# Two-layer sequence model: state-space layer, retention layer, final norm

A Trainium2 kernel in Tile, and a series of changes to it. Each change is traced through the code, then its result is given.

`Layer0` projects the input per group through split-precision matmuls (`mm3`), runs 32 chunked scan visits, and normalises each group's `yT` tiles, which go to the DRAM tiles `ysp`. `OutProj` reads those blocks back for a projection, `Layer1` runs four retention heads into `osp`, and a second `OutProj` feeds `Final`, which adds the residual and applies the last norm. `merge` interleaves generators by the key (steps done + offset) / weight, and this fixes the order in which the code writes its instructions. Tile derives all semaphores from the tile accesses and reuses the `bufs` slots of each tag. While `Layer0.run` is inside `manual_schedule`, PE also keeps the written order.

## The inputs

The reference program's inputs, by name, type and shape:

~~~text
x: float32 [1, 1024, 1024]
positions: int32 [1, 1024]
l0_norm: float32 [1024]
l0_w_in: float32 [1024, 6176]
l0_conv_w: float32 [4, 4096]
l0_conv_b: float32 [4096]
l0_dt_bias: float32 [32]
l0_a_log: float32 [32]
l0_d_skip: float32 [32]
l0_gnorm: float32 [2048]
l0_w_out: float32 [2048, 1024]
l1_norm: float32 [1024]
l1_w_in: float32 [1024, 6144]
l1_gnorm: float32 [2048]
l1_w_out: float32 [2048, 1024]
l2_norm: float32 [1024]
l2_w_in: float32 [1024, 3664]
l2_idx_knorm: float32 [64]
l2_w_out: float32 [1024, 1024]
l3_norm: float32 [1024]
l3_w_in: float32 [1024, 6176]
l3_conv_w: float32 [4, 4096]
l3_conv_b: float32 [4096]
l3_dt_bias: float32 [32]
l3_a_log: float32 [32]
l3_d_skip: float32 [32]
l3_gnorm: float32 [2048]
l3_w_out: float32 [2048, 1024]
final_norm: float32 [1024]
~~~

## The kernel

This version passes the check below. Parts that the changes do not touch are left out, as marked.

~~~python
import math
from contextlib import ExitStack
from fractions import Fraction
import numpy as np
import concourse.bacc as bacc
import concourse.bass as bass
import concourse.tile as tile
from concourse import mybir
from concourse.bass_utils import run_bass_kernel_spmd
F32 = mybir.dt.float32
F32R = mybir.dt.float32r
I32 = mybir.dt.int32
AF = mybir.ActivationFunctionType
ALU = mybir.AluOpType
PSUM = bass.MemoryType.PSUM
DRAM = bass.MemoryType.DRAM
P = 128
T = 1024
D = 1024
KT = D // P
NC = T // P
HALF = 512
EPS = 1e-6
SSD_G = 8
SSD_H = 32
SSD_HD = 64
RH = 4
DV = 512
MAGIC = 12582912.0
RSQRT_SEED = float(0x5F3759DF)
VO = dict(n0=0, gn0=8, n1=24, gn1=32, fn=48, dsk=56, cw=72, dtb=232, alog=264)
NV = 296
CO = dict(ident=0, tri=128, rowq=256, rowk=288, inv=320)
NCONST = 321
SCRATCH = 1024
LINE = 2048
XS = 1152
PAD = 1952
RPAD = 2016
def two_pi_parts(bits, count):
    rest = Fraction(884279719003555, 140737488355328) + Fraction(
        2 * 0x11A62633145C07, 2 ** 106
    ) + Fraction(2 * 0x0, 1)
    parts = []
    for _ in range(count):
        e = 0
        while Fraction(2) ** e > rest:
            e -= 1
        while Fraction(2) ** (e + 1) <= rest:
            e += 1
        q = Fraction(2) ** (e - bits + 1)
        part = (rest // q) * q
        parts.append(part)
        rest -= part
    return parts
class Ctx:
    pass
def merge(*seqs):
    gens = [[iter(q[0]), q[1], 0, q[2] if len(q) > 2 else 0.5] for q in seqs]
    while gens:
        gens.sort(key=lambda e: (e[2] + e[3]) / e[1])
        e = gens[0]
        try:
            next(e[0])
            e[2] += 1
        except StopIteration:
            gens.pop(0)
def take(gen, n):
    for _ in range(n):
        if next(gen, StopIteration) is StopIteration:
            return
        yield
def urgent(tc, gen):
    while True:
        with tc.high_priority():
            if next(gen, StopIteration) is StopIteration:
                return
        yield
def chain(*gens):
    for g in gens:
        yield from g
def drain(gen):
    for _ in gen:
        pass
def split(nc, hi, lo, src):
    nc.scalar.copy(hi, src)
    nc.vector.tensor_tensor(lo, src, hi.bitcast(F32), ALU.subtract)
class WStream:
    def __init__(self, nc, cx, srcs, ahead, name, pools=None):
        self.nc, self.cx, self.srcs, self.ahead, self.name = nc, cx, srcs, ahead, name
        self.pools = pools or [(cx.gp, 2)]
        self.ring = [pl for pl, n in self.pools for _ in range(n)]
        self.ready, self.next = [], 0
    def prep(self):
# ... lines 95 to 98 left out
        raw = self.cx.gp.tile([P, 1024], F32, tag="raw", bufs=self.cx.rawb, name=f"{self.name}r{i}")
# ... lines 100 to 102 left out
        hi = pool.tile([P, 1024], F32R, tag="whi", bufs=n, name=f"{self.name}h{i}")
        lo = pool.tile([P, 1024], F32R, tag="wlo", bufs=n, name=f"{self.name}l{i}")
        split(nc, hi, lo, raw)
        self.ready.append((hi, lo))
        self.next += 1
    def get(self):
        while len(self.ready) < 1 + self.ahead and self.next < len(self.srcs):
            self.prep()
        return self.ready.pop(0)
def mm3(nc, ps, ahi, alo, bhi, blo, first, last):
    nc.tensor.matmul(ps, ahi, bhi, start=first, stop=False)
    nc.tensor.matmul(ps, ahi, blo, start=False, stop=False)
    nc.tensor.matmul(ps, alo, bhi, start=False, stop=last)
class Layer0:
    def __init__(self, tc, cx):
        self.tc, self.cx, nc = tc, cx, tc.nc
        self.nc = nc
        con = cx.con
        self.es = ExitStack()
        self.ps = self.es.enter_context(tc.tile_pool(name="ps0", bufs=1, space=PSUM))
        self.sb = self.es.enter_context(tc.tile_pool(name="sb0", bufs=1, side="right"))
        self.ident = con[:, CO["ident"] : CO["ident"] + P]
        self.ones, self.ones_r = cx.ones, cx.ones_r
        self.tri = con[:, CO["tri"] : CO["tri"] + P]
        idx = {}
        for g in range(SSD_G):
            for j in range(2):
                idx[("z", g, j)] = 2 * g + j
                idx[("x", g, j)] = 16 + 2 * g + j
            idx[("B", g)] = 32 + g
            idx[("C", g)] = 40 + g
        self.steps = [[("B", 0), ("C", 0), ("x", 0, 0), ("x", 0, 1)]]
        for g in range(SSD_G):
            nxt = [("B", g + 1), ("C", g + 1), ("x", g + 1, 0), ("x", g + 1, 1)] if g + 1 < SSD_G else []
            self.steps.append(nxt + [("z", g, 0), ("z", g, 1)])
        seq = [s for st in self.steps for s in st]
        self.ws = WStream(nc, cx, [cx.w0[idx[s]] for s in seq], 1, "w0")
        self.S = [dict() for _ in range(SSD_G)]
        self.rstd = self.tile([P, T], "rstd", 1, "rstd0")
        self.dt_ps, self.first_banks = {}, []
    def tile(self, shape, tag, bufs, name):
        return self.sb.tile(shape, F32, tag=tag, bufs=bufs, name=name)
    def xtile(self, name):
        return self.cx.xs.tile([P, XS], F32, tag="xs", bufs=8, name=name)
    def load_x(self):
        nc, cx = self.nc, self.cx
        self.xr = [self.tile([P, T], "yT", 4, f"xr{k}") for k in range(4)]
        for i in range(2):
            t = self.tile([P, 2, T], "acb", 2, f"xr{4 + 2 * i}")
            self.xr += [t[:, 0, :], t[:, 1, :]]
        self.hh = [cx.act.tile([P, T], F32R, tag="act", bufs=16, name=f"hh{k}") for k in range(KT)]
        self.hl = [cx.act.tile([P, T], F32R, tag="act", bufs=16, name=f"hl{k}") for k in range(KT)]
    def split_x(self, h):
        nc, cx = self.nc, self.cx
        sl = slice(h * HALF, (h + 1) * HALF)
        if h == 0:
            self.wdt = self.tile([P, KT * SSD_H], "xdt", 2, "wdt")
            nc.scalar.dma_start(self.wdt, cx.wdt)
        for k in range(KT):
            nc.sync.dma_start(self.xr[k][:, sl], cx.xT[k][:, sl])
            if h == 0 and k == 3:
                self.ws.prep()
            if h == 0 and k == 7:
                nc.sync.dma_start(cx.con, cx.con_src)
                self.ws.prep()
        if h == 0:
            for k in range(KT):
                gain = cx.vec[:, VO["n0"] + k : VO["n0"] + k + 1]
                ws = slice(k * SSD_H, (k + 1) * SSD_H)
                nc.vector.tensor_scalar(self.wdt[:, ws], self.wdt[:, ws], gain, None, ALU.mult)
        for k in range(KT):
            xs = self.xr[k][:, sl]
            gain = cx.vec[:, VO["n0"] + k : VO["n0"] + k + 1]
            nc.scalar.activation(self.hh[k][:, sl], xs, AF.Copy, scale=gain)
            nc.vector.scalar_tensor_tensor(
                self.hl[k][:, sl], xs, gain, self.hh[k][:, sl].bitcast(F32), ALU.mult, ALU.subtract
            )
    def squares(self, h):
        nc, cx = self.nc, self.cx
        sl = slice(h * HALF, (h + 1) * HALF)
        for k in range(KT):
            nc.scalar.activation(self.xr[k][:, sl], self.xr[k][:, sl], AF.Square)
        n = KT
        while n > 1:
            n //= 2
            for k in range(n):
                eng = nc.vector if h and k % 2 == 0 else nc.gpsimd
                eng.tensor_tensor(self.xr[k][:, sl], self.xr[k][:, sl], self.xr[k + n][:, sl], ALU.add)
    def stats(self, h):
        nc, cx = self.nc, self.cx
        sl = slice(h * HALF, (h + 1) * HALF)
        pst = self.ps.tile([P, HALF], F32, tag="pst", bufs=1, name=f"st{h}")
        nc.tensor.matmul(pst, self.ones, self.xr[0][:, sl], start=True, stop=True)
        nc.scalar.activation(self.rstd[:, sl], pst, AF.Ln, scale=1.0 / D, bias=cx.eps)
        nc.scalar.activation(self.rstd[:, sl], self.rstd[:, sl], AF.Exp, scale=-0.5)
    def project(self, w, h, name):
        pt = self.first_banks.pop(0) if self.first_banks else self.cx.mm_tile(name)
        sl = slice(h * HALF, (h + 1) * HALF)
        for k in range(KT):
            ks = slice(k * P, (k + 1) * P)
            mm3(self.nc, pt, w[0][:, ks], w[1][:, ks], self.hh[k][:, sl], self.hl[k][:, sl], k == 0, k == KT - 1)
        return pt
    def dt_project(self, h):
        nc = self.nc
        sl = slice(h * HALF, (h + 1) * HALF)
        pt = self.dt_ps[h] = self.ps.tile([P, HALF], F32, tag="py", bufs=2, name=f"dt{h}")
        for k in range(KT):
            q = k % 4
            nc.tensor.matmul(
                pt[32 * q : 32 * q + 32], self.wdt[:, k * SSD_H : (k + 1) * SSD_H], self.xr[k][:, sl],
                start=k < 4, stop=k >= 4,
            )
    def decay(self):
        nc, cx, vec, ident = self.nc, self.cx, self.cx.vec, self.ident
        W = NC * SSD_H
        dtP = self.tile([P, T], "eab", 2, "dtP")
        for h in range(2):
            sl = slice(h * HALF, (h + 1) * HALF)
            nc.vector.tensor_tensor(dtP[:, sl], self.dt_ps[h], self.rstd[:, sl], ALU.mult)
        pre = self.tile([P, NC, SSD_H], "tof", 2, "dtpre")
        for h in range(2):
            pt = cx.mm_tile(f"dtt{h}")
            for c in range(4):
                nc.tensor.transpose(
                    pt[:, c * P : (c + 1) * P], dtP[:, h * HALF + c * P : h * HALF + (c + 1) * P], ident
                )
            nc.vector.tensor_reduce(
                pre[:, 4 * h : 4 * h + 4, :], pt.rearrange("p (c q h) -> p c h q", c=4, q=4),
                mybir.AxisListType.X, ALU.add,
            )
        nc.vector.tensor_tensor(
            pre, pre, vec[:, None, VO["dtb"] : VO["dtb"] + SSD_H].to_broadcast([P, NC, SSD_H]), ALU.add
        )
        pt = pre.rearrange("p c h -> p (c h)")
        small = lambda nm: self.tile([P, W], nm, 1, nm)
        temp = lambda tag, nm: self.tile([P, W], tag, 2, nm)
# ... lines 239 to 241 left out
        nc.vector.tensor_scalar(dt, pt, 0.0, None, ALU.max)
        nc.scalar.activation(e, e, AF.Exp, scale=-1.0)
        nc.vector.tensor_scalar(u, e, 1.0, None, ALU.add)
        nc.scalar.activation(l, u, AF.Ln)
# ... lines 246 to 250 left out
        nc.vector.tensor_tensor(dt, dt, l, ALU.add)
        ea = vec[:, VO["alog"] : VO["alog"] + SSD_H]
        nc.scalar.activation(ea, ea, AF.Exp)
        nc.vector.scalar_tensor_tensor(
# ... lines 255 to 257 left out
        yield
        pc = cx.mm_tile("pcum")
        nc.tensor.matmul(pc[:, :W], self.tri, a, start=True, stop=True)
        pw = cx.mm_tile("ptot")
        nc.tensor.matmul(pw[:, :W], self.ones, a, start=True, stop=True)
        self.acum, self.cdb, self.wde, self.dth = small("acum"), small("cdb"), small("wde"), small("dth")
        nc.vector.tensor_copy(self.acum, pc[:, :W])
# ... lines 265 to 271 left out
        acT = self.tile([P, 2 * P], "tof", 2, "acT")
# ... lines 273 to 275 left out
        acd = cx.dram.tile([NC * SSD_H, P], F32, name="acd")
# ... lines 277 to 281 left out
        self.mask4 = self.tile([P, P], "mask4", 1, "mask4")
        nc.vector.tensor_scalar(self.mask4, self.tri, 0.25, None, ALU.mult)
        yield
    def conv_unit(self, s):
# ... lines 286 to 298 left out
        acc = self.tile([P, T], "acc", 2, f"acc{ci}")
# ... lines 300 to 307 left out
    def z_unit(self, s):
# ... lines 309 to 311 left out
        w = self.tile([P, T], "w", 2, f"w{g}_{j}")
        for h in range(2):
            pt = self.project(ws, h, f"z{g}_{j}_{h}")
            sl = slice(h * HALF, (h + 1) * HALF)
            th = self.tile([P, HALF], "th", 1, f"tz{g}{j}{h}")
# ... lines 317 to 320 left out
        self.S[g][("z", j)] = w
    def units(self, lst):
        for s in lst:
            if s[0] == "z":
                yield from self.z_unit(s)
            else:
                yield from self.conv_unit(s)
    def load_decay(self, g, q):
        nc, st = self.nc, self.S[g]
        tensor, off = self.acd
        acb = st["acb", q] = self.tile([P, 4, 4, P], "acb", 2, f"acb{g}_{q}")
        nc.sync.dma_start(
            acb.rearrange("p c h l -> p c (h l)"),
            bass.AP(
                tensor=tensor, offset=off + (q * 4 * SSD_H + g * 4) * P,
                ap=[[0, P], [SSD_H * P, 4], [1, 4 * P]],
            ),
        )
    def front_pe(self, g, v):
        nc, st, ident = self.nc, self.S[g], self.ident
        BT, CT, X = st[("B",)], st[("C",)], [st[("x", 0)], st[("x", 1)]]
        pa = self.ps.tile([P, 2, 512], F32, tag="pa", bufs=1, name=f"pa{g}_{v}")
        for i in range(2):
            cs = slice((2 * v + i) * P, (2 * v + i + 1) * P)
            for j in range(2):
                nc.tensor.transpose(pa[:, i, j * P : (j + 1) * P], X[j][:, cs], ident)
            nc.tensor.transpose(pa[:, i, 2 * P : 3 * P], BT[:, cs], ident)
            nc.tensor.matmul(pa[:, i, 3 * P :], BT[:, cs], CT[:, cs], start=True, stop=True)
        return pa
    def front(self, g, v, pa):
# ... lines 351 to 358 left out
        bn = self.tile([P, 2, P], "bn", 2, f"bn{g}_{v}")
        cp = nc.scalar.copy(bn[:, :n, :], pa[:, :n, 2 * P : 3 * P])
        xde = self.tile([P, 2, 256], "xde", 2, f"xde{g}_{v}")
        nc.vector.tensor_tensor(hv(xde, n), hv(pa, n), bc(self.wde, n), ALU.mult)
        xdt = self.tile([P, 2, 256], "xdt", 2, f"xdt{g}_{v}")
        nc.vector.tensor_tensor(hv(xdt, 2), hv(pa, 2), bc(self.dth, 2), ALU.mult)
        cbm = self.tile([P, 2, P], "cbm", 2, f"cbm{g}_{v}")
# ... lines 366 to 369 left out
        ce = self.tile([P, 2, 4, P], "eab", 2, f"ce{g}_{v}")
# ... lines 371 to 387 left out
    def visit(self, k):
# ... lines 389 to 395 left out
        if v == 0:
            self.S[g]["yT"] = [self.tile([P, T], "yT", 4, f"yT{g}_{j}") for j in range(2)]
# ... lines 398 to 404 left out
        pst = self.ps.tile([P, 2, 256], F32, tag="pst", bufs=1, name=f"pst{g}_{v}")
# ... lines 406 to 408 left out
        for i, c in enumerate(chunks):
# ... lines 410 to 412 left out
            s2 = self.tile([P, 256], "S", 3, f"S{g}_{c}")
            if state is None:
                nc.vector.tensor_copy(s2, pst[:, i, :])
            else:
                col = c * SSD_H + g * 4
                cd = self.cdb[:, col : col + 4].unsqueeze(2).to_broadcast([P, 4, 64])
                nc.gpsimd.tensor_tensor(hv(s2), hv(state), cd, ALU.mult)
                nc.vector.tensor_tensor(s2, s2, pst[:, i, :], ALU.add)
            state = s2
        st["state"] = state
        pa = self.front_pe(*nx) if nx else None
        py = self.ps.tile([P, 2, 2, P], F32, tag="py", bufs=2, name=f"py{g}_{v}")
        for i, c in enumerate(chunks):
            s = before[c]
            for j in range(2):
                out = [py[64 * hh : 64 * hh + 64, j, i, :] for hh in range(2)]
                for hh in range(2):
                    h = 2 * j + hh
                    nc.tensor.matmul(
                        out[hh], xdt[:, i, h * 64 : (h + 1) * 64], m[:, i, h, :], start=True, stop=s is None
                    )
                if s is not None:
                    for hh in range(2):
                        h = 2 * j + hh
                        nc.tensor.matmul(
                            out[hh], s[:, h * 64 : (h + 1) * 64], ce[:, i, h, :], start=False, stop=True
                        )
        cs = slice(2 * v * P, (2 * v + 2) * P)
        for j in range(2):
            nc.vector.scalar_tensor_tensor(
                yT[j][:, cs], X[j][:, cs], self.dsk2[:, 2 * g + j : 2 * g + j + 1],
                py[:, j].rearrange("p c l -> p (c l)"), ALU.mult, ALU.add,
            )
        self.fr = self.front(*nx, pa) if nx else None
    def visits(self):
        for k in range(SSD_G * NC // 2):
            self.visit(k)
            yield
    def norm(self, g, lo, hi):
        nc, cx, st = self.nc, self.cx, self.S[g]
        yT, n, sl = st["yT"], hi - lo, slice(lo, hi)
        for j in range(2):
            nc.vector.tensor_tensor(yT[j][:, sl], yT[j][:, sl], st[("z", j)][:, sl], ALU.mult)
        yield
        sq = [self.tile([P, T], "acc", 2, f"nsq{g}_{j}_{lo}") for j in range(2)]
        for j in range(2):
            nc.scalar.activation(sq[j][:, :n], yT[j][:, sl], AF.Square)
        nc.gpsimd.tensor_tensor(sq[0][:, :n], sq[0][:, :n], sq[1][:, :n], ALU.add)
        yield
        rs = sq[1]
        for b in range(n // HALF):
            bs = slice(b * HALF, (b + 1) * HALF)
            pn = cx.mm_tile(f"pn{g}_{lo}_{b}")
            nc.tensor.matmul(pn, self.ones, sq[0][:, bs], start=True, stop=True)
            nc.scalar.activation(rs[:, bs], pn, AF.Ln, scale=1.0 / 256, bias=cx.eps4)
        nc.scalar.activation(rs[:, :n], rs[:, :n], AF.Exp, scale=-0.5)
        for j in range(2):
            gcol = VO["gn0"] + 2 * g + j
            nc.vector.scalar_tensor_tensor(
                yT[j][:, sl], yT[j][:, sl], cx.vec[:, gcol : gcol + 1], rs[:, :n], ALU.mult, ALU.mult
            )
            nc.sync.dma_start(cx.ysp[2 * g + j][:, sl], yT[j][:, sl])
        yield
    def run(self, tail, start):
# ... lines 477 to 480 left out
        self.squares(0)
        first, second = self.units([("B", 0)]), self.units([("C", 0)])
        fb = self.ps.tile([P, 2, 512], F32, tag="pa", bufs=1, name="fb")
        self.first_banks = [fb[:, 0, :], fb[:, 1, :]]
# ... lines 485 to 494 left out
        drain(second)
        vs = self.visits()
        with self.tc.manual_schedule(engines={mybir.EngineType.PE}):
            u = chain(self.units(self.steps[0][2:]), self.units(self.steps[1]))
            dec = self.decay()
            for n in (2, 5, 1):
                drain(take(u, n))
                next(dec)
            drain(dec)
            for q in range(2):
                self.load_decay(0, q)
            drain(take(u, 3))
            self.fr = self.front(0, 0, self.front_pe(0, 0))
            for _ in range(2):
                drain(take(u, 2))
                drain(take(vs, 1))
            u = chain(u, self.units(self.steps[2]))
            for _ in range(2):
                drain(take(u, 2))
                drain(take(vs, 1))
            merge((self.norm(0, 0, T), 4, 1.0), (u, 9), (take(vs, 4), 4, 1.0))
            for g in range(2, SSD_G - 1):
                merge((self.norm(g - 1, 0, T), 4, 1.0), (self.units(self.steps[g + 1]), 12), (take(vs, 4), 4, 1.0))
            g = SSD_G - 1
            start()
            merge((self.norm(g - 1, 0, T), 4), (self.units(self.steps[g + 1]), 4), (take(vs, 2), 2, 1.0))
            nm = self.norm(g, 0, HALF)
            with self.tc.high_priority():
                drain(take(nm, 2))
            drain(take(tail, 2))
            with self.tc.high_priority():
                drain(nm)
            drain(take(vs, 1))
            drain(take(tail, 2))
            drain(vs)
            drain(take(tail, 1))
        merge((self.norm(g, HALF, T), 3), (tail, 1))
        self.es.close()
class OutProj:
    def __init__(self, tc, cx, wsrc, ysrc, name, slots, early, raw, evac, lead=1):
        self.raw = raw
        self.tc, self.cx, self.nc = tc, cx, tc.nc
        self.seq = [(0, d, i) for i in range(2) for d in range(lead)]
        self.seq += [(0, d, i) for d in range(lead, KT) for i in range(2)]
        self.seq += [(1, d, i) for d in range(KT) for i in range(2)]
        self.ws = WStream(tc.nc, cx, [wsrc[d][i] for _, d, i in self.seq], 1, name)
        self.ysrc, self.name, self.slots, self.early, self.evac = ysrc, name, slots, early, evac
        self.ys = {}
    def load(self, h, i, slots=None, raw=None):
        nc, cx = self.nc, self.cx
        if (h, i) in self.ys:
            return
        hs, ls = slots or [self.slots(i)] * 2
        rs = raw or self.raw(h)
        raw = rs[0].tile([P, 2, HALF], F32, tag=rs[1], bufs=rs[2], name=f"{self.name}yr{h}_{i}")
        for j in range(2):
            nc.sync.dma_start(raw[:, j, :], self.ysrc[2 * i + j][:, h * HALF : (h + 1) * HALF])
        hi = hs[0].tile([P, 2, HALF], F32R, tag=hs[1], bufs=hs[2], name=f"{self.name}yh{h}_{i}")
        lo = ls[0].tile([P, 2, HALF], F32R, tag=ls[1], bufs=ls[2], name=f"{self.name}yl{h}_{i}")
        split(nc, hi, lo, raw)
        self.ys[h, i] = (hi, lo)
    def gen(self):
        nc, cx = self.nc, self.cx
        pts = {}
        for h, d, i in self.seq:
            if i == 0:
                pts[d] = cx.mm_tile(f"{self.name}p{h}_{d}")
            pt = pts[d]
            w = self.ws.get()
            for kk in range(8):
                k = 8 * i + kk
                if kk % 2 == 0:
                    for a in range(k // 2, min(k // 2 + 2, 8)):
                        if h or a < 7 or k == 14:
                            self.load(h, a)
                hi, lo = self.ys[h, k // 2]
                ks = slice(kk * P, (kk + 1) * P)
                mm3(nc, pt, w[0][:, ks], w[1][:, ks], hi[:, k % 2, :], lo[:, k % 2, :], k == 0, k == 15)
            if i == 1:
                self.evac(h, d, pt)
                a = d - (KT - 1 - len(self.early))
                if h == 0 and 0 <= a < len(self.early):
                    self.load(1, a, self.early[a])
            yield
class Rope:
    def __init__(self, tc, cx, sb, tmp):
        self.nc, self.cx, self.tmp = tc.nc, cx, tmp
        self.cos = sb.tile([P, T], F32, name="cosT")
        self.sin = sb.tile([P, T], F32, name="sinT")
    def half(self, h):
        nc, cx = self.nc, self.cx
        sl = slice(h * HALF, (h + 1) * HALF)
        t1, t2 = [self.tmp.tile([P, 2, HALF], F32, tag="yraw", bufs=3, name=f"rp{i}_{h}") for i in range(2)]
        ang, na, nb, r = t1[:, 0, :], t1[:, 1, :], t2[:, 0, :], t2[:, 1, :]
# ... lines 589 to 606 left out
        for n, i in order:
            step(n, c[i] if n is na else c[i] + c[i + 1], src)
            src = r
            if i == 2:
                yield
        lim = 3.1415925
        nc.vector.tensor_scalar(r, r, lim, -lim, ALU.min, ALU.max)
        nc.scalar.activation(self.sin[:, sl], r, AF.Sin)
        nc.scalar.activation(r, r, AF.Abs)
        nc.scalar.activation(self.cos[:, sl], r, AF.Sin, scale=-1.0, bias=cx.halfpi)
        yield
class Layer1:
    def __init__(self, tc, cx):
        self.tc, self.cx, self.nc = tc, cx, tc.nc
        self.ident = cx.con[:, CO["ident"] : CO["ident"] + P]
        self.ones = cx.ones
        self.tri = cx.con[:, CO["tri"] : CO["tri"] + P]
        self.h, self.acc = {}, {}
    def take_h(self, h, d, pt):
        nc, cx = self.nc, self.cx
        sl = slice(h * HALF, (h + 1) * HALF)
        res = cx.tp.tile([P, HALF], F32, tag="res", bufs=2, name=f"res{h}_{d}")
# ... lines 629 to 633 left out
        ht = pool.tile([P, 2, HALF], F32R, tag=tag, bufs=bufs, name=f"h1_{h}_{d}")
# ... lines 635 to 637 left out
        sq = cx.tp.tile([P, HALF], F32, tag="sq", bufs=2, name=f"hsq{h}_{d}")
# ... lines 639 to 660 left out
    def start(self):
        tc, cx = self.tc, self.cx
        self.es = ExitStack()
        self.ps = self.es.enter_context(tc.tile_pool(name="psL", bufs=1, space=PSUM))
        self.sb = self.es.enter_context(tc.tile_pool(name="sbL", bufs=1, reuse_waits="tile"))
        self.es.enter_context(tc.tile_pool(name="spad", bufs=1)).tile([P, 48], F32, name="spad")
        self.gB = self.es.enter_context(tc.tile_pool(name="gB", bufs=1, reuse_waits="tile"))
        seq = []
        for h in range(RH):
            seq += [cx.w1qk[4 * h + i] for i in range(4)]
            seq += [cx.w1g[4 * h + i] for i in range(4)]
            seq += [cx.w1v[4 * h + i] for i in range(4)]
        self.ws = WStream(self.nc, cx, seq, 1, "w1", [(cx.gp, 2), (self.gB, 3)])
    def tile(self, shape, tag, bufs, name, dt=F32):
        return self.sb.tile(shape, dt, tag=tag, bufs=bufs, name=name)
    def qk_unit(self, hd, which, dst):
        nc = self.nc
        w = [self.ws.get(), self.ws.get()]
        for h in range(2):
# ... lines 680 to 690 left out
            o = self.cx.xs.tile([P, 2, HALF], F32, tag="xs", bufs=8, name=f"{which}r{hd}_{h}")
            cos, sin = self.rope.cos[:, sl], self.rope.sin[:, sl]
            for j in range(2):
                t1 = self.cx.tp.tile([P, HALF], F32, tag="res", bufs=2, name=f"rt{which}{hd}{h}{j}")
# ... lines 695 to 698 left out
            yield
    def block(self, ws, t, name):
        pt = self.cx.mm_tile(name)
        h, i = divmod(t, 4)
        ts = slice(i * P, (i + 1) * P)
        for k in range(KT):
            ht = self.h[h, k]
            w = ws[k // 2]
            ns = slice((k % 2) * HALF, (k % 2 + 1) * HALF)
            mm3(self.nc, pt, ht[:, 0, ts], ht[:, 1, ts], w[0][:, ns], w[1][:, ns], k == 0, k == KT - 1)
            if k == 3:
                yield None
        yield pt
    def head(self, hd, tail=None):
        nc, cx = self.nc, self.cx
        Q, K, G, V = [], [], [], {}
# ... lines 715 to 717 left out
        for t in range(NC):
            for pt in self.block(ws, t, f"g{hd}_{t}"):
                if pt is not None:
                    sg = self.tile([P, DV], "sg", 9, f"sg{hd}_{t}")
# ... lines 722 to 725 left out
        def v_block(t):
            for pt in self.block(ws, t, f"v{hd}_{t}"):
                if pt is not None:
                    vh = self.tile([P, DV], "vh", 2, f"vh{hd}_{t}", F32R)
                    vl = self.tile([P, DV], "vl", 2, f"vl{hd}_{t}", F32R)
                    r = self.rnat[:, t : t + 1]
                    nc.scalar.activation(vh, pt, AF.Copy, scale=r)
                    nc.vector.scalar_tensor_tensor(vl, pt, r, vh.bitcast(F32), ALU.mult, ALU.subtract)
                    V[t] = (vh, vl)
                yield
# ... lines 736 to 749 left out
    def front(self, hd, c, Q, K):
# ... lines 751 to 755 left out
        pk = self.ps.tile([P, 512], F32, tag="pk", bufs=1, name=f"pk{hd}_{c}")
# ... lines 757 to 762 left out
        if c < NC - 1:
            kh = self.tile([P, 256], "kh", 2, f"kh{hd}_{c}", F32R)
            kl = self.tile([P, 256], "kl", 2, f"kl{hd}_{c}", F32R)
# ... lines 766 to 768 left out
        sc = self.tile([P, P], "sc", 2, f"sc{hd}_{c}")
        nc.vector.scalar_tensor_tensor(sc, pk[:, 256:384], rowk, self.tri, ALU.mult, ALU.mult)
        sh = self.tile([P, P], "sh", 2, f"sh{hd}_{c}", F32R)
        sl = self.tile([P, P], "sl", 2, f"sl{hd}_{c}", F32R)
        split(nc, sh, sl, sc)
        qs = None
        if c:
            qh = self.tile([P, 2, P], "qh", 2, f"qh{hd}_{c}", F32R)
            ql = self.tile([P, 2, P], "ql", 2, f"ql{hd}_{c}", F32R)
# ... lines 778 to 780 left out
    def back(self, hd, c, fr, V, G, st):
# ... lines 782 to 785 left out
        po = self.ps.tile([P, DV], F32, tag="po", bufs=1, name=f"po{hd}_{c}")
# ... lines 787 to 791 left out
        if c < NC - 1:
            pS = self.ps.tile([P, 2, DV], F32, tag="S", bufs=1, name=f"pS{hd}_{c}")
# ... lines 794 to 798 left out
            sh = self.tile([P, 2, DV], "Sh", 1, f"Sh{hd}_{c}", F32R)
            sl = self.tile([P, 2, DV], "Sl", 1, f"Sl{hd}_{c}", F32R)
            if c == 0:
                sf = st["f"] = self.tile([P, 2, DV], "Sf", 1, f"Sf{hd}")
# ... lines 803 to 808 left out
        o2 = self.tile([P, DV], "o2", 2, f"o2_{hd}_{c}")
        one = lambda n, dt=F32: self.tile([P, 1], n, 2, f"{n}{hd}_{c}", dt)
# ... lines 811 to 821 left out
        pr = self.ps.tile([P, 4, P], F32, tag="pr", bufs=1, name=f"pr{hd}_{c}")
        for i in range(4):
            nc.tensor.transpose(pr[:, i, :], o2[:, i * P : (i + 1) * P], self.ident)
        oT = self.tile([P, 4, P], "oT", 2, f"oT{hd}_{c}")
        gn = cx.vec[:, VO["gn1"] + 4 * hd : VO["gn1"] + 4 * hd + 4]
        nc.vector.tensor_tensor(oT, pr, gn.unsqueeze(2).to_broadcast([P, 4, P]), ALU.mult)
        for i in range(4):
            nc.sync.dma_start(cx.osp[4 * hd + i][:, c * P : (c + 1) * P], oT[:, i, :])
class Final:
    def __init__(self, tc, cx, sb, outT):
        self.nc, self.cx, self.sb, self.outT = tc.nc, cx, sb, outT
        self.acc, self.keep, self.last = {}, {}, {}
        self.ones = cx.ones
    def evac(self, h, d, pt):
        nc, cx = self.nc, self.cx
        sl = slice(h * HALF, (h + 1) * HALF)
        r = self.sb.tile([P, HALF], F32, tag="sg", bufs=9, name=f"h2_{h}_{d}")
        nc.sync.dma_start(r, cx.h1d[d][:, sl])
        nc.vector.tensor_tensor(r, r, pt, ALU.add)
        self.keep[h, d] = r
        sq = cx.tp.tile([P, HALF], F32, tag="sq", bufs=2, name=f"fsq{h}_{d}")
        nc.scalar.activation(sq, r, AF.Square)
        gain = cx.vec[:, VO["fn"] + d : VO["fn"] + d + 1]
        nc.scalar.activation(r, r, AF.Copy, scale=gain)
        if h and d == KT - 2:
            self.cx.tc.keep_in_program_order(
                nc.scalar.preload_act_table_set("natural_log_exp_and_others")
            )
        if d == KT - 1:
            self.last[h] = sq
            return
        if d:
            nc.vector.tensor_tensor(sq, sq, self.acc[h], ALU.add)
        self.acc[h] = sq
    def norm(self, h):
        nc, cx = self.nc, self.cx
        sl = slice(h * HALF, (h + 1) * HALF)
        pst = cx.mm_tile(f"fst{h}")
        nc.tensor.matmul(pst, self.ones, self.acc[h], start=True, stop=False)
        nc.tensor.matmul(pst, self.ones, self.last[h], start=False, stop=True)
        rs = cx.tp.tile([P, HALF], F32, tag="res", bufs=2, name=f"frs{h}")
        nc.scalar.activation(rs, pst, AF.Ln, scale=1.0 / D, bias=cx.eps)
        nc.scalar.activation(rs, rs, AF.Exp, scale=-0.5)
        for k in range(KT):
            r = self.keep[h, k]
            nc.vector.tensor_tensor(r, r, rs, ALU.mult)
            (nc.sync if k % 2 else nc.scalar).dma_start(self.outT[k][:, sl], r)
def body(tc, aps):
    nc = tc.nc
    cx = Ctx()
    cx.tc = tc
    cx.xT, cx.w0, cx.pos = aps["xT"], aps["w0"], aps["pos"]
    cx.wdt = aps["wdt"]
    cx.w1qk, cx.w1g, cx.w1v = aps["w1qk"], aps["w1g"], aps["w1v"]
    with ExitStack() as es:
        cpool = es.enter_context(tc.tile_pool(name="cpool", bufs=1))
        cx.gp = es.enter_context(tc.tile_pool(name="gp", bufs=1))
        cx.dram = es.enter_context(tc.tile_pool(name="dram", bufs=1, space=DRAM))
        cx.mm = es.enter_context(tc.tile_pool(name="mm", bufs=1, space=PSUM))
        cx.mm_tile = lambda name: cx.mm.tile([P, HALF], F32, tag="mm", bufs=3, name=name)
        cx.tp = es.enter_context(tc.tile_pool(name="tp", bufs=1))
        cx.rawb = 2
        cx.vec = cpool.tile([P, NV], F32, name="vec")
        cx.con = cpool.tile([P, NCONST], F32, name="con")
        nc.sync.dma_start(cx.vec, aps["vec"])
        cx.con_src = aps["con"]
        cx.ones_r = cpool.tile([P, P], F32R, name="ones_r")
        cx.ones = cx.ones_r.bitcast(F32)
        nc.gpsimd.memset(cx.ones, 1.0)
        cst = cpool.tile([P, 3], F32, name="cst")
        cpool.tile([P, PAD // 4], F32, name="pad")
        for i, (nm, v) in enumerate((("eps", EPS), ("eps4", 4 * EPS), ("halfpi", math.pi / 2))):
            nc.gpsimd.memset(cst[:, i : i + 1], v)
            setattr(cx, nm, cst[:, i : i + 1])
        cx.ysp = [cx.dram.tile([P, T], F32, name=f"ysp{k}") for k in range(16)]
        cx.osp = [cx.dram.tile([P, T], F32, name=f"osp{k}") for k in range(16)]
        cx.h1d = [cx.dram.tile([P, T], F32, name=f"h1d{k}") for k in range(KT)]
        rpad = es.enter_context(tc.tile_pool(name="rpad", bufs=1, side="right"))
        rpad.tile([P, RPAD // 4], F32, name="rpad")
        cx.xs = es.enter_context(tc.tile_pool(name="xs", bufs=1, side="right"))
        act_es = ExitStack()
        cx.act = act_es.enter_context(tc.tile_pool(name="actp", bufs=1))
        l0 = Layer0(tc, cx)
        l1 = Layer1(tc, cx)
        op0 = OutProj(tc, cx, aps["w0o"], cx.ysp, "o0", lambda i: (cx.act, "act", 16), [], lambda h: (l0.sb, "yT", 4), l1.take_h, 3)
        g0 = op0.gen()
        def start():
            slot = (cx.xs, "xs", 8)
            for i in range(2):
                op0.load(0, i, (slot, slot), (cx.gp, "raw", 2))
        l0.run(take(g0, 6), start)
        hpool = es.enter_context(tc.tile_pool(name="hp", bufs=1, side="right", reuse_waits="tile"))
        with tc.tile_pool(name="tmp0", bufs=1, side="right", reuse_waits="tile") as tmp:
            l1.hpool = hpool
            l1.rnat = hpool.tile([P, P], F32, name="rnat")
            l1.rope = rope = Rope(tc, cx, hpool, tmp)
            slot = (tmp, "early", 2)
            op0.early = [(slot, slot)]
            op0.raw = lambda h: (tmp, "yraw", 3)
            merge((take(g0, 7), 7), (rope.half(0), 3))
            drain(take(g0, 5))
            merge((take(g0, 4), 4), (l1.stats(0), 2))
            merge((take(g0, 6), 6), (rope.half(1), 3))
            drain(g0)
        act_es.close()
        l1.start()
        hd = l1.head(0)
        merge((take(hd, 3), 3), (l1.stats(1), 2))
        drain(hd)
        for i in range(1, RH - 1):
            drain(l1.head(i))
        fin = Final(tc, cx, l1.sb, aps["outT"])
        xs, h1, sg = (cx.xs, "xs", 8), (hpool, "h1", 12), (l1.sb, "Sf", 1)
        op1 = OutProj(
            tc, cx, aps["w1o"], cx.osp, "o1", lambda i: xs if i < 2 else h1,
# ... lines 937 to 967 left out
    def put(name, a):
        v[:, VO[name] : VO[name] + a.shape[1]] = a
# ... lines 970 to 993 left out
def kernel(**inputs):
    arrays = pack(inputs)
    nc = bacc.Bacc("TRN2", target_bir_lowering=False, num_devices=1, dynamic_dma_scratch_size=SCRATCH)
    aps = {
        k: nc.dram_tensor(k, a.shape, mybir.dt.from_np(a.dtype), kind="ExternalInput").ap()
        for k, a in arrays.items()
    }
    aps["outT"] = nc.dram_tensor("outT", (KT, P, T), F32, kind="ExternalOutput").ap()
# ... lines 1002 to 1009 left out
~~~

## The check

Each version is built for the chip and then run in the instruction-level simulator with its race detector on. The run must end, and the outputs must be finite and agree with the reference within bounds. A version can fail by a data race (a PSUM bank conflict among them), a semaphore race, a deadlock, NaN or inf, wrong values, a read of memory that it has not written, or a refusal by the build. The simulator fills memory that was never written with NaN and refuses most reads of bytes that still belong to an earlier tile. Tile gives a tile its slot at its first write; tiles of one tag take their slots in the order in which the code first writes them, while other ready work may be reordered; a deadlock over slots is found when the kernel is built.

## Change 1, to the kernel above

~~~diff
--- before.py
+++ after.py
@@ -859,6 +859,7 @@
         pst = cx.mm_tile(f"fst{h}")
         nc.tensor.matmul(pst, self.ones, self.acc[h], start=True, stop=False)
         nc.tensor.matmul(pst, self.ones, self.last[h], start=False, stop=True)
+        nc.scalar.preload_act_table_set("natural_log_exp_and_others")
         rs = cx.tp.tile([P, HALF], F32, tag="res", bufs=2, name=f"frs{h}")
         nc.scalar.activation(rs, pst, AF.Ln, scale=1.0 / D, bias=cx.eps)
         nc.scalar.activation(rs, rs, AF.Exp, scale=-0.5)
~~~

The change adds a `preload_act_table_set("natural_log_exp_and_others")` call in `Final.norm`, between the matmuls into `pst` and the `Ln` activation. Two things are to be checked: whether the added call, issued without `keep_in_program_order`, is accepted by the build and given a valid place in the schedule, and whether every scalar activation that runs around it finds its function in the active table set.

`preload_act_table_set` takes a set name and no tile, and `evac` already issues the same call with the same name. Without `keep_in_program_order` nothing pins it, so Tile may put it at another point of the scalar stream. It reads and writes no tile, so it needs no slot and adds no data dependency. The dependencies between `pst`, `rs` and `r` stay as they are, and every place in the stream is legal for it.

The activations behind it in `norm` are `AF.Ln` and `AF.Exp`, and the named set holds both. `evac` uses `AF.Square` and `AF.Copy`. The Trainium skill, "ScalarE: Activation LUTs", states that a pass of the compiler back end puts a table load before every activation that needs one. A moved call can therefore cost a further load, but no activation runs without its function. `rs` still becomes the exponential of -0.5 times the logarithm of `pst` / `D` + `eps`, and `pst` is complete after the matmul with `stop=True`.

Verdict: it passes the check.

Result: the version passed the check.

## Change 2, to the kernel above

~~~diff
--- before.py
+++ after.py
@@ -458,12 +458,18 @@
         for j in range(2):
             nc.scalar.activation(sq[j][:, :n], yT[j][:, sl], AF.Square)
         nc.gpsimd.tensor_tensor(sq[0][:, :n], sq[0][:, :n], sq[1][:, :n], ALU.add)
+        parts = [(self.ones, sq[0])]
+        if g < SSD_G - 2:
+            hl = [self.sb.tile([P, T], F32R, tag="w", bufs=2, name=f"n{i}_{g}") for i in range(2)]
+            split(nc, *hl, sq[0])
+            parts = [(cx.ones_x, t) for t in hl]
         yield
         rs = sq[1]
         for b in range(n // HALF):
             bs = slice(b * HALF, (b + 1) * HALF)
             pn = cx.mm_tile(f"pn{g}_{lo}_{b}")
-            nc.tensor.matmul(pn, self.ones, sq[0][:, bs], start=True, stop=True)
+            for i, (one, t) in enumerate(parts):
+                nc.tensor.matmul(pn, one, t[:, bs], start=i == 0, stop=i == len(parts) - 1)
             nc.scalar.activation(rs[:, bs], pn, AF.Ln, scale=1.0 / 256, bias=cx.eps4)
         nc.scalar.activation(rs[:, :n], rs[:, :n], AF.Exp, scale=-0.5)
         for j in range(2):
@@ -512,9 +518,9 @@
             for _ in range(2):
                 drain(take(u, 2))
                 drain(take(vs, 1))
-            merge((self.norm(0, 0, T), 4, 1.0), (u, 9), (take(vs, 4), 4, 1.0))
+            merge((self.norm(0, 0, T), 4), (u, 9), (take(vs, 4), 4, 1.0))
             for g in range(2, SSD_G - 1):
-                merge((self.norm(g - 1, 0, T), 4, 1.0), (self.units(self.steps[g + 1]), 12), (take(vs, 4), 4, 1.0))
+                merge((self.norm(g - 1, 0, T), 4), (self.units(self.steps[g + 1]), 12), (take(vs, 4), 4, 1.0))
             g = SSD_G - 1
             start()
             merge((self.norm(g - 1, 0, T), 4), (self.units(self.steps[g + 1]), 4), (take(vs, 2), 2, 1.0))
@@ -888,6 +894,8 @@
         cx.ones_r = cpool.tile([P, P], F32R, name="ones_r")
         cx.ones = cx.ones_r.bitcast(F32)
         nc.gpsimd.memset(cx.ones, 1.0)
+        cx.ones_x = cpool.tile([P, P], F32R, name="ones_x")
+        nc.vector.tensor_copy(cx.ones_x, cx.ones)
         cst = cpool.tile([P, 3], F32, name="cst")
         cpool.tile([P, PAD // 4], F32, name="pad")
         for i, (nm, v) in enumerate((("eps", EPS), ("eps4", 4 * EPS), ("halfpi", math.pi / 2))):
~~~

The change splits `sq[0]` in `norm` into two F32R tiles of tag `w` for the earlier groups, sums them against a new `ones_x`, and drops the 1.0 offsets given to `norm` in two merges. Two things are to be checked: whether the split tiles and the `z_unit` tiles can all get the two `w` slots in the written order, and whether SBUF still holds every pool with `ones_x` added.

For a group that splits, `norm` step 1 multiplies `yT` by its group's two `z` tiles, their last use; step 2 writes the two split tiles; step 3 holds the `pn` matmuls that read them. With offset 0.5 their `merge` keys are 0.125, 0.375 and 0.625. In the loop over `g`, six units have weight 12, so the first `z` half is index 8 with key 0.708, behind step 3. In the merge with `(u, 9)` it is index 5, key 0.611, so PE meets its matmuls before step 3. Those fill one of three `mm` slots, not `w`; the two `pn` tiles take the next two, PE reaches them, and both `w` slots free. Groups 6 and 7 do not split.

`ones_x` takes 512 bytes per partition. In layer 0 the printed tiles of `cpool`, `gp`, `tp` and `actp`, each padded to 32 bytes, take 103,808 bytes and those of `rpad`, `xs` and `sb0` 124,384, together 228,192. The Trainium skill, "SBUF — State Buffer", gives 229,376; less the 1,024 of `SCRATCH`, 228,352 remain. The printed tiles of the later phases take less.

Verdict: it passes the check.

Result: the version passed the check.

## Change 3, on top of change 2

~~~diff
--- before.py
+++ after.py
@@ -35,7 +35,7 @@
 SCRATCH = 1024
 LINE = 2048
 XS = 1152
-PAD = 1952
+PAD = 1440
 RPAD = 2016
 def two_pi_parts(bits, count):
     rest = Fraction(884279719003555, 140737488355328) + Fraction(
@@ -865,12 +865,18 @@
         pst = cx.mm_tile(f"fst{h}")
         nc.tensor.matmul(pst, self.ones, self.acc[h], start=True, stop=False)
         nc.tensor.matmul(pst, self.ones, self.last[h], start=False, stop=True)
+        nc.scalar.preload_act_table_set("natural_log_exp_and_others")
         rs = cx.tp.tile([P, HALF], F32, tag="res", bufs=2, name=f"frs{h}")
         nc.scalar.activation(rs, pst, AF.Ln, scale=1.0 / D, bias=cx.eps)
         nc.scalar.activation(rs, rs, AF.Exp, scale=-0.5)
         for k in range(KT):
             r = self.keep[h, k]
-            nc.vector.tensor_tensor(r, r, rs, ALU.mult)
+            gain = cx.vec[:, VO["fn"] + k : VO["fn"] + k + 1]
+            if h and k % 4 == 3:
+                nc.scalar.activation(r, r, AF.Copy, scale=gain)
+                nc.gpsimd.tensor_tensor(r, r, rs, ALU.mult)
+            else:
+                nc.vector.scalar_tensor_tensor(r, r, gain, rs, ALU.mult, ALU.mult)
             (nc.sync if k % 2 else nc.scalar).dma_start(self.outT[k][:, sl], r)
 def body(tc, aps):
     nc = tc.nc
~~~

The change lowers `PAD` to 1440, adds a table preload in `Final.norm`, and multiplies by the `fn` gain there, using the scalar engine and GPSIMD for some second-half tiles. Two things are to be checked: whether the preload leaves every nearby activation with its function in the active table set, and whether each `keep[h, k]` is multiplied by its gain exactly once across `evac` and `norm`.

The preload names `"natural_log_exp_and_others"`, and that set holds both functions that follow on `rs`, `AF.Ln` and `AF.Exp`. For `AF.Copy` and `AF.Square` the back end puts a load wherever one is needed. The smaller `PAD` only shrinks a tile whose handle is dropped. None of this changes a value.

`evac` stores `r` as `keep[h, d]` and then runs `nc.scalar.activation(r, r, AF.Copy, scale=gain)` in place, with column `VO["fn"] + d`. All 16 kept tiles therefore enter `norm` already multiplied by their gain.

In `norm`, 14 of them pass through `nc.vector.scalar_tensor_tensor(r, r, gain, rs, ALU.mult, ALU.mult)`, with column `VO["fn"] + k`, the same column again. The two with `h` = 1 and `k` 3 or 7 pass through a second `AF.Copy` with `scale=gain` and then the GPSIMD multiply by `rs`. On both paths the gain is applied twice, so `outT` receives the normalised value times the square of its gain, and every row whose gain is not 1 is wrong.

Verdict: it gives wrong values.

Result: the version gave wrong values.

~~~text
output 0 (1, 1024, 1024): relative error 1.706e+00 (under 2e-2 is asked for); farthest at (0, 568, 924): 39.80765914916992 for 14.342676162719727
~~~

## Change 4, to the kernel above

~~~diff
--- before.py
+++ after.py
@@ -864,7 +864,12 @@
         nc.scalar.activation(rs, rs, AF.Exp, scale=-0.5)
         for k in range(KT):
             r = self.keep[h, k]
-            nc.vector.tensor_tensor(r, r, rs, ALU.mult)
+            gain = cx.vec[:, VO["fn"] + k : VO["fn"] + k + 1]
+            if h and k % 4 == 3:
+                nc.scalar.activation(r, r, AF.Copy, scale=gain)
+                nc.gpsimd.tensor_tensor(r, r, rs, ALU.mult)
+            else:
+                nc.vector.scalar_tensor_tensor(r, r, gain, rs, ALU.mult, ALU.mult)
             (nc.sync if k % 2 else nc.scalar).dma_start(self.outT[k][:, sl], r)
 def body(tc, aps):
     nc = tc.nc
~~~

The change makes `Final.norm` multiply each tile by its `fn` gain together with `rs`, using the scalar engine and GPSIMD for `k` 3 and 7 of the second half. Two things are to be checked: whether each `keep[h, k]` is multiplied by its gain exactly once across `evac` and `norm`, and whether the in-place activation, GPSIMD multiply and output `dma_start` on `r` are ordered.

`evac` adds the residual into `r`, stores it as `keep[h, d]`, squares it into `sq`, and then runs `nc.scalar.activation(r, r, AF.Copy, scale=gain)` in place. Its gain is column `VO["fn"] + d` of `cx.vec`, so the kept tile already carries one factor. The new code in `norm` takes column `VO["fn"] + k`, the same column for the same tile. In 14 of the 16 tiles `scalar_tensor_tensor` multiplies by `gain` and by `rs`; in the other two a second `AF.Copy` scales by `gain` and GPSIMD multiplies by `rs`. Each tile gets its gain twice.

The ordering holds. The activation, the GPSIMD multiply and the `dma_start` all access the same tile `r`, so Tile records each read after write and emits the waits between the engines; `r` and `rs` lie in SBUF, which GPSIMD can reach.

The stored output is therefore the normalised value times the gain squared, and it departs from the reference by a further factor of the gain in every row whose gain is not 1.

Verdict: it gives wrong values.

Result: the version gave wrong values.

~~~text
output 0 (1, 1024, 1024): relative error 1.706e+00 (under 2e-2 is asked for); farthest at (0, 568, 924): 39.8076286315918 for 14.342676162719727
~~~

## Change 5, on top of change 2

This one passes the check and is taken as given; some later changes start from it.

~~~diff
--- before.py
+++ after.py
@@ -35,7 +35,7 @@
 SCRATCH = 1024
 LINE = 2048
 XS = 1152
-PAD = 1952
+PAD = 1440
 RPAD = 2016
 def two_pi_parts(bits, count):
     rest = Fraction(884279719003555, 140737488355328) + Fraction(
~~~

## Change 6, on top of change 5

~~~diff
--- before.py
+++ after.py
@@ -459,7 +459,7 @@
             nc.scalar.activation(sq[j][:, :n], yT[j][:, sl], AF.Square)
         nc.gpsimd.tensor_tensor(sq[0][:, :n], sq[0][:, :n], sq[1][:, :n], ALU.add)
         parts = [(self.ones, sq[0])]
-        if g < SSD_G - 2:
+        if g < SSD_G - 1:
             hl = [self.sb.tile([P, T], F32R, tag="w", bufs=2, name=f"n{i}_{g}") for i in range(2)]
             split(nc, *hl, sq[0])
             parts = [(cx.ones_x, t) for t in hl]
~~~

The change raises the bound on `g` in `norm` by one, so that group 6 also splits `sq[0]` into two F32R tiles of tag `w`. Two things are to be checked: whether `split` reads only columns of `sq[0]` that the same `norm` call wrote, and whether `n0_6`, `n1_6`, `w7_0` and `w7_1` can each get one of the two `w` slots in the order the merge writes them.

`norm(6, 0, T)` has `n` = 1024, so the squares and the GPSIMD add write all the columns of `sq[0]` that `split` reads. That place holds.

`w` has two slots. In the merge that holds `norm(6, 0, T)`, `norm` and `units` both start at key 0.125. `norm` runs step 1, whose multiplies end the use of `w6_0` and `w6_1`; `units` then runs both halves of `z` 7, 0, since the tie at 0.375 leaves it in front; `norm` step 2 follows. The first writes are `w7_0`, `n0_6`, `n1_6`, `w7_1`.

`w7_0` and `n0_6` fill both slots, so `n1_6` waits. `n0_6` stays held, because the subtract in `split` reads it to write `n1_6`. `w7_0` stays held until `norm(g, HALF, T)` multiplies it into `yT` columns from 512 on. The last two of the 32 visits write those columns, and `manual_schedule` keeps their matmuls on PE behind the `pn` matmul that reads `n1_6`. `n1_6` thus waits for `w7_0`, that for the visits, and they for `n1_6`, with no slot free.

Verdict: it deadlocks.

Result: the version deadlocked.

~~~text
DeadlockException: Deadlock detected!
Tile res0_2_5807 (needed by I-5808, InstDMACopy from kernel.py::635) is waiting for a slot of tag 'res' of pool 'tp' (bufs=2); all of that tag's slots are held by res0_0_5696, res0_1_5759.
Tile n1_6_5262 (needed by I-5264, InstTensorTensor from kernel.py::87) is waiting for a slot of tag 'w' of pool 'sb0' (bufs=2); all of that tag's slots are held by n0_6_5261, w7_0_5197.
Tile o0r3_5615 (needed by I-5616, InstDMACopy from kernel.py::100) is waiting for a slot of tag 'raw' of pool 'gp' (bufs=2); all of that tag's slots are held by o0r1_5466, o0r2_5518.
Tile o0h1_5468 (needed by I-5470, InstTensorCopy from kernel.py::86) is waiting for a slot of tag 'whi' of pool 'gp' (bufs=2); all of that tag's slots are held by o0h0_5462, w0h47_5193.
[cut]
~~~

## Change 7, on top of change 5

~~~diff
--- before.py
+++ after.py
@@ -142,6 +142,9 @@
         self.dt_ps, self.first_banks = {}, []
     def tile(self, shape, tag, bufs, name):
         return self.sb.tile(shape, F32, tag=tag, bufs=bufs, name=name)
+    def spare(self, i, name):
+        tag, bufs = (("pst", 1), ("py", 2))[i]
+        return self.ps.tile([P, HALF], F32, tag=tag, bufs=bufs, name=name)
     def xtile(self, name):
         return self.cx.xs.tile([P, XS], F32, tag="xs", bufs=8, name=name)
     def load_x(self):
@@ -221,7 +224,7 @@
             nc.vector.tensor_tensor(dtP[:, sl], self.dt_ps[h], self.rstd[:, sl], ALU.mult)
         pre = self.tile([P, NC, SSD_H], "tof", 2, "dtpre")
         for h in range(2):
-            pt = cx.mm_tile(f"dtt{h}")
+            pt = self.spare(1, f"dtt{h}")
             for c in range(4):
                 nc.tensor.transpose(
                     pt[:, c * P : (c + 1) * P], dtP[:, h * HALF + c * P : h * HALF + (c + 1) * P], ident
@@ -467,7 +470,7 @@
         rs = sq[1]
         for b in range(n // HALF):
             bs = slice(b * HALF, (b + 1) * HALF)
-            pn = cx.mm_tile(f"pn{g}_{lo}_{b}")
+            pn = self.spare(b, f"pn{g}_{lo}_{b}")
             for i, (one, t) in enumerate(parts):
                 nc.tensor.matmul(pn, one, t[:, bs], start=i == 0, stop=i == len(parts) - 1)
             nc.scalar.activation(rs[:, bs], pn, AF.Ln, scale=1.0 / 256, bias=cx.eps4)
@@ -518,12 +521,12 @@
             for _ in range(2):
                 drain(take(u, 2))
                 drain(take(vs, 1))
-            merge((self.norm(0, 0, T), 4), (u, 9), (take(vs, 4), 4, 1.0))
+            merge((u, 9), (take(vs, 4), 4, 1.0), (self.norm(0, 0, T), 4))
             for g in range(2, SSD_G - 1):
-                merge((self.norm(g - 1, 0, T), 4), (self.units(self.steps[g + 1]), 12), (take(vs, 4), 4, 1.0))
+                merge((self.units(self.steps[g + 1]), 12), (take(vs, 4), 4, 1.0), (self.norm(g - 1, 0, T), 4))
             g = SSD_G - 1
             start()
-            merge((self.norm(g - 1, 0, T), 4), (self.units(self.steps[g + 1]), 4), (take(vs, 2), 2, 1.0))
+            merge((self.units(self.steps[g + 1]), 4), (take(vs, 2), 2, 1.0), (self.norm(g - 1, 0, T), 4))
             nm = self.norm(g, 0, HALF)
             with self.tc.high_priority():
                 drain(take(nm, 2))
~~~

The change moves the `dtt` and `pn` PSUM tiles from `mm` to the `pst` and `py` tags through a new `spare`, and lists `norm` last in three merges. Two things are to be checked: whether `pst` and `py` slots free in time for `visit`, `decay` and `norm` under the fixed PE order, and whether each `w` slot's last reader in `norm` can run before its next tile's first write.

`dt_ps[0]` and `dt_ps[1]` hold the two `py` slots until the vector multiplies into `dtP`, which `decay` writes before its transposes; `dtt0` and `dtt1` follow and are freed by `tensor_reduce`. In `norm`, bank 0 uses `pst` and bank 1 `py`, 2 KiB each. A visit's `pst` is freed by the `s2` writes and its `py` by the `scalar_tensor_tensor` into `yT`, both fed by matmuls ahead of the `pn` matmuls on PE. `Ln` then frees `pn`.

The keys of `norm` stay 0.125, 0.375 and 0.625; list order settles only ties. In the loop over `g` the first `z` half has key 0.708, behind every `w` reader. In the first merge it has 0.611, ahead of step 3, but its matmuls fill an `mm` slot and `pn` takes `pst` and `py`, so PE reaches the readers of the split tiles. In the merge with `norm` of group 6, `w7_0` is written ahead of its step 1, whose vector multiplies need only earlier visits and `z` units and are not bound by PE order. Group 6 does not split.

Verdict: it passes the check.

Result: the version passed the check.

## Change 8, to the kernel above

~~~diff
--- before.py
+++ after.py
@@ -555,27 +555,26 @@
         self.ys[h, i] = (hi, lo)
     def gen(self):
         nc, cx = self.nc, self.cx
-        pts = {}
-        for h, d, i in self.seq:
-            if i == 0:
-                pts[d] = cx.mm_tile(f"{self.name}p{h}_{d}")
-            pt = pts[d]
-            w = self.ws.get()
-            for kk in range(8):
-                k = 8 * i + kk
-                if kk % 2 == 0:
-                    for a in range(k // 2, min(k // 2 + 2, 8)):
-                        if h or a < 7 or k == 14:
-                            self.load(h, a)
-                hi, lo = self.ys[h, k // 2]
-                ks = slice(kk * P, (kk + 1) * P)
-                mm3(nc, pt, w[0][:, ks], w[1][:, ks], hi[:, k % 2, :], lo[:, k % 2, :], k == 0, k == 15)
-            if i == 1:
-                self.evac(h, d, pt)
-                a = d - (KT - 1 - len(self.early))
-                if h == 0 and 0 <= a < len(self.early):
-                    self.load(1, a, self.early[a])
-            yield
+        for h in range(2):
+            for d in range(KT):
+                pt = cx.mm_tile(f"{self.name}p{h}_{d}")
+                for i in range(2):
+                    w = self.ws.get()
+                    for kk in range(8):
+                        k = 8 * i + kk
+                        if kk % 2 == 0:
+                            for a in range(k // 2, min(k // 2 + 2, 8)):
+                                if h or a < 7 or k == 14:
+                                    self.load(h, a)
+                        hi, lo = self.ys[h, k // 2]
+                        ks = slice(kk * P, (kk + 1) * P)
+                        mm3(nc, pt, w[0][:, ks], w[1][:, ks], hi[:, k % 2, :], lo[:, k % 2, :], k == 0, k == 15)
+                    if i == 1:
+                        self.evac(h, d, pt)
+                        a = d - (KT - 1 - len(self.early))
+                        if h == 0 and 0 <= a < len(self.early):
+                            self.load(1, a, self.early[a])
+                    yield
 class Rope:
     def __init__(self, tc, cx, sb, tmp):
         self.nc, self.cx, self.tmp = tc.nc, cx, tmp
~~~

The change rewrites `OutProj.gen` as nested loops over `h`, `d` and `i` in place of iterating over `self.seq`, and keeps one `pt` at a time. Two things are to be checked: whether each `self.ws.get()` returns the weight block for the `h`, `d` and `i` being computed, and whether every `ysrc` block that `load` reads has been written by the time its step is issued.

`WStream` takes its sources in the order of `self.seq`. For `op0`, `lead` is 3, so the list begins (0,0,0), (0,1,0), (0,2,0), (0,0,1). The nested loops ask for (0,0,0), (0,0,1), (0,1,0). The second `self.ws.get()` therefore returns `wsrc[1][0]` to the step that needs `wsrc[0][1]`, and its products are wrong.

`run` drains two steps of `nm`, which is `self.norm(g, 0, HALF)` with `g` = 7, and then `drain(take(tail, 2))`. The second tail step now has `i` = 1, so `k` runs from 8 to 15, and at `k == 14` it calls `load(0, 7)`. That is a DMA read of columns 0 to 511 of `ysp[14]` and `ysp[15]`. The `dma_start` that writes them is in the third step of `nm`, issued by `drain(nm)` after these tail steps. Tile keeps the traced order of these conflicting accesses, so the read comes first and takes 128 × 512 unwritten elements of each, which are NaN. This is met first, because wrong weights show only when outputs are compared.

Verdict: it produces NaN or inf.

Result: the version produced NaN or inf.

~~~text
NonfiniteError: ysp14_93 has 65536 nan elements, 100%
~~~
